# A change to a kernel

A Trainium2 kernel in raw Bass for eight cores. Each change is traced through the code before it is run; then its result is given, and at the end why.

## The inputs

From the reference program:

~~~python
D_MODEL = 2048
BATCH = 1
SEQ = 512
DEPTH = 1
DEC_BATCH = 1
DEC_SEQ = 64
PAST_LEN = 1024
CHUNK = 64
N_HEADS = D_MODEL // 256
HEAD_DIM = 128
D_ATTN = N_HEADS * HEAD_DIM
D_CONV = D_MODEL // 2
CONV_WIDTH = 31
Q_BLOCK = 128
EPS = 1e-6
D_IN = 4 * D_ATTN + N_HEADS + 3 * D_CONV + 2 * D_MODEL
kernel_name = "fox_conformer_gated_hybrid_stream_step"
_drawn_inputs = setup_inputs
def setup_inputs(seed: int = 0) -> dict:
    key = jax.random.key(seed)
    ks = jax.random.split(key, 24)
    n = jax.random.normal
    D = D_MODEL
    return {
        "x_prompt": n(ks[0], (BATCH, SEQ, D), jnp.float32),
        "x_sample": n(ks[1], (DEC_BATCH, DEC_SEQ, D), jnp.float32),
        "c_prompt": n(ks[2], (BATCH, D), jnp.float32),
        "c_sample": n(ks[3], (DEC_BATCH, D), jnp.float32),
        "cache_k": n(ks[4], (DEPTH, DEC_BATCH, PAST_LEN, N_HEADS, HEAD_DIM), jnp.float32),
        "cache_v": n(ks[5], (DEPTH, DEC_BATCH, PAST_LEN, N_HEADS, HEAD_DIM), jnp.float32),
        "cache_logf": jax.nn.log_sigmoid(3.0 + 0.5 * n(ks[6], (DEPTH, DEC_BATCH, PAST_LEN, N_HEADS), jnp.float32)),
        "state_conv": 0.5 * n(ks[7], (DEPTH, DEC_BATCH, CONV_WIDTH - 1, D_CONV), jnp.float32),
        "w_ada": 0.3 * D ** -0.5 * n(ks[8], (DEPTH, D, 3 * D), jnp.float32),
        "b_ada": 0.02 * n(ks[9], (DEPTH, 3 * D), jnp.float32),
        "norm_g": 1.0 + 0.05 * n(ks[10], (DEPTH, D), jnp.float32),
        "w_in": D ** -0.5 * n(ks[11], (DEPTH, D, D_IN), jnp.float32),
        "b_f": 3.0 + 0.5 * n(ks[12], (DEPTH, N_HEADS), jnp.float32),
        "q_norm_g": 1.0 + 0.05 * n(ks[13], (DEPTH, HEAD_DIM), jnp.float32),
        "k_norm_g": 1.0 + 0.05 * n(ks[14], (DEPTH, HEAD_DIM), jnp.float32),
        "conv_w": CONV_WIDTH ** -0.5 * n(ks[15], (DEPTH, CONV_WIDTH, D_CONV), jnp.float32),
        "conv_b": 0.02 * n(ks[16], (DEPTH, D_CONV), jnp.float32),
        "conv_ln_g": 1.0 + 0.05 * n(ks[17], (DEPTH, D_CONV), jnp.float32),
        "conv_ln_b": 0.02 * n(ks[18], (DEPTH, D_CONV), jnp.float32),
        "w_oa": D_ATTN ** -0.5 * n(ks[19], (DEPTH, D_ATTN, D), jnp.float32),
        "w_ob": D_CONV ** -0.5 * n(ks[20], (DEPTH, D_CONV, D), jnp.float32),
        "w_out": D ** -0.5 * n(ks[21], (DEPTH, D, D), jnp.float32),
    }
def setup_inputs(seed=0):
    import zlib
    import numpy as np
    out = dict(_drawn_inputs(seed))
    spreads = {}
    factors = {'cache_k': 8.0,
     'cache_v': 8.0,
     'cache_logf': 8.0,
     'state_conv': 3.671,
     'q_norm_g': 8.0,
     'conv_b': 8.0,
     'conv_ln_g': 27.187,
     'conv_ln_b': 64.0}
    for name, (base, spread) in spreads.items():
        noise = np.random.default_rng([zlib.crc32(name.encode()), seed]).standard_normal(out[name].shape)
        drawn = base * np.exp(spread * noise) if base else spread * noise
        out[name] = __import__('jax').numpy.asarray(drawn.astype(out[name].dtype))
    for name, factor in factors.items():
        out[name] = (out[name] * factor).astype(out[name].dtype)
    return out
~~~

## The kernel

This version passes the check below. Parts that the changes do not touch are left out, as marked.

~~~python
from contextlib import ExitStack
import concourse.bass as bass
from concourse import mybir
F32 = mybir.dt.float32
F32R = mybir.dt.float32r
ACT = mybir.ActivationFunctionType
ALU = mybir.AluOpType
AX = mybir.AxisListType
P = 128
D = 2048
KT = D // P
H = 8
DA = H * P
SEQ, NEW, PAST = 512, 64, 1024
# ... lines 15 to 17 left out
WIN = 512
# ... lines 19 to 23 left out
ST = WIN // P
CT = PAST // P
SHARED = WIN - NEW
PAST0 = PAST - SHARED
KEYS = WIN + PAST0
KEY_T = (KEYS + P - 1) // P
# ... lines 30 to 36 left out
UW = 1024
RING = 12
PARTS = 8
LANDED = RING - 4
LEAD_M = 4
LEAD_G = 4
LEAD = PARTS - 1
CW = 512
CK = UW // CW
HC = CW // P
PIECES = KT // CK
HEADS0 = 3
KV0 = 2 * HEADS0 + 1
KV0_W = KV0 * P
# ... lines 51 to 56 stand in the diff
F_ROWS = 48
B_KV, B_TURN, B_SC, B_SS = 2, 3, 4, 7
B_AV = B_SC + 2
B_K3 = KV0 - 1
B_F = 6
def make_plan():
    stream = []
# ... lines 64 to 72 stand in the diff
    def chunk(name, c):
        return [("chunk", name, c, q) for q in range(PIECES)]
    def mixed(kv, own, n):
        out = []
        for i, u in enumerate(own):
            out.append(u)
            if i * n // len(own) != (i + 1) * n // len(own):
                out.append(next(gates))
            if kv and i % (len(own) // 2) == len(own) // 2 - 1:
                out.append(kv.pop(0))
# ... lines 83 to 100 left out
    def at(engine, n, *stage):
        stages[engine].setdefault(n, []).append(stage)
    def pe(n, us, *stage):
        at("pe", n, *stage)
        busy[n] += us
    def ended(n):
        return sum(busy[:n + 1])
    def begins(us, n):
        m = n + 1
        while m < len(stream) - 1 and ended(m - 1) < ended(n) + us:
            m += 1
        return m
    def follows(us, n):
        m = n
# ... lines 115 to 121 stand in the diff
    at("act", n, "forget_exp")
    n = begins(4, n)
    at("dve", n, "forget_log")
    n = follows(6, n)
    pe(n, 2, "forget_sums")
    at("dve", n + 1, "bias")
# ... lines 128 to 131 left out
    bias = follows(4, n)
# ... lines 133 to 236 left out
    for j in range(KT // HC):
# ... lines 238 to 246 left out
        at("dve", where["out", j, PIECES - 1] + 1, "residual", j)
    return stream, stages
STREAM, PLAN = make_plan()
STEPS = len(STREAM) + 2
RAW_ONLY = ("ada", "gate")
SPLIT = {}
for _n, _u in enumerate(STREAM):
    if _u[0] not in RAW_ONLY:
# ... lines 255 to 260 stand in the diff
_n = FIRST
for _s in range(FIRST - 1, len(STREAM)):
    AHEAD[_s] = []
    while _n < len(STREAM) and (_s < FIRST and _n < FIRST + LEAD or _s >= FIRST and _n <= _s + LANDED
                                 and SPLIT.get(_n, 0) <= len([u for u in SPLIT if u <= _s]) - 1 + (LEAD if _s < FIRST_M else LEAD_M)):
        AHEAD[_s].append(_n)
        _n += 1
TWO_BANKS = len([u for u in STREAM[:WHERE["kv", H - 1, 1, KT // KV_K - 1]] if u[0] == "chunk" and u[3] == 0])
GATES = [u for u in STREAM if u[0] == "gate"]
CHUNKS = [u[1:3] for u in STREAM if u[0] == "chunk" and u[3] == 0]
TURNED = [s[1:] for n in range(STEPS) for s in PLAN["pe"].get(n, []) if s[0] == "turn"]
LAST_M = WHERE["chunk", "mb", KT // HC - 1, PIECES - 1]
def multiplied(n):
    return SPLIT[n] + 1
def chunk_done(name, c):
    return multiplied(WHERE["chunk", name, c, PIECES - 1])
def build(nc, a, o):
    ctx = ExitStack()
    with ctx:
        top = [((nc.sbuf_base + 63) // 64) * 64]
        def room(nbytes):
            at = top[0]
            top[0] += (nbytes + 31) // 32 * 32
            return at
        def place(name, shape, at, dt=F32):
            return nc.alloc_sbuf_tensor_at(name, shape, dt, offset=at)
        def sb(name, shape, dt=F32):
            n = 4
            for s in shape[1:]:
                n *= s
            return place(name, shape, room(n), dt)
# ... lines 292 to 298 stand in the diff
        x_t = place("x_t", [P, KT, WIN], x_at)
        h_lo = place("h_lo", [P, KT, WIN], x_at, F32R)
        top_was, top[0] = top[0], h_at
        x_own = sb("x_own", [OWN, D])
        b_gate = sb("b_gate", [OWN, D])
# ... lines 304 to 307 left out
        mg = sb("mg", [OWN, CW])
        mg_a = sb("mg_a", [OWN, CW])
# ... lines 310 to 313 left out
        ones = sb("ones", [P, P])
# ... lines 315 to 317 left out
        after = sb("after", [P, P])
# ... lines 319 to 321 left out
        c_silu = sb("c_silu", [P, KT])
# ... lines 323 to 334 left out
        shift_c = sb("shift_c", [P, KT])
        shift_s = sb("shift_s", [P, KT])
        scale_c = sb("scale_c", [P, KT])
# ... lines 338 to 363 left out
        ada_acc = place("ada_acc", [P, 2, 2, CW], gate_at)
# ... lines 365 to 367 left out
        rstd_x = place("rstd_x", [P, WIN], kv_at + 16 * WIN)
# ... lines 369 to 380 left out
        wf = place("wf", [P, KT, 32 + F_ROWS], pt_at + 4 * KT * H, F32R)
# ... lines 382 to 384 left out
        kn = place("kn", [P, WIN], kn_at)
        sq = place("sq", [P, WIN], kn_at + 4 * WIN)
        sq_lo = place("sq_lo", [P, WIN], kn_at + 4 * WIN, F32R)
        sq_hi = sb("sq_hi", [P, WIN], F32R)
        sq_c = place("sq_c", [P, H, OWN], kn_at)
        m_sig = place("m_sig", [OWN, 2, D], head_at)
        assert head_at + 4 * 2 * D <= kn_at
        ps = ctx.enter_context(nc.psum_tensor("ps", [P, 8, 512], F32))
        def sem(name):
            return ctx.enter_context(nc.semaphore(name))
        first_in, const_in, mask_landed, state_in = sem("first_in"), sem("const_in"), sem("mask_landed"), sem("state_in")
# ... lines 396 to 408 stand in the diff
        gp_done, gn_done, g_window, g_hi_ready, g_ready = sem("gp_done"), sem("gn_done"), sem("g_window"), sem("g_hi_ready"), sem("g_ready")
        chunk_read, turned, turn_read = sem("chunk_read"), sem("turned"), sem("turn_read")
        q_squared, q_summed, q_rooted, nat_ready = sem("q_squared"), sem("q_summed"), sem("q_rooted"), sem("nat_ready")
        qn_ready, sig_ready = sem("qn_ready"), sem("sig_ready")
        kinv_ready = sem("kinv_ready")
        sq_ready, sq_lo_ready, ss_done, root_ready, k_normed, kn_ready = (
            sem(n) for n in ("sq_ready", "sq_lo_ready", "ss_done", "root_ready", "k_normed", "kn_ready"))
        kv_kept, sel_ready, past_landed, pastv_landed = sem("kv_kept"), sem("sel_ready"), sem("past_landed"), sem("pastv_landed")
        sc_done, max_ready, exp_done = sem("sc_done"), sem("max_ready"), sem("exp_done")
        inv_ready, tr_done, pt_ready, av_done = sem("inv_ready"), sem("tr_done"), sem("pt_ready"), sem("av_done")
        attended, u_ready, conv_done, conv_tap = sem("attended"), sem("u_ready"), sem("conv_done"), sem("conv_tap")
        tail_ready = sem("tail_ready")
        m_ready, ya_turned, ya_hi_ready, ya_lo_ready = sem("m_ready"), sem("ya_turned"), sem("ya_hi_ready"), sem("ya_lo_ready")
        logf_stored, conv_stored, k_stored, v_stored, y_stored = (
            sem(n) for n in ("logf_stored", "conv_stored", "k_stored", "v_stored", "y_stored"))
        late_in, gate_summed, gate_ready = sem("late_in"), sem("gate_summed"), sem("gate_ready")
        sum_done, centred, sqc_ready = sem("sum_done"), sem("centred"), sem("sqc_ready")
        ln_rooted, ln_scaled, ln_silued, yb_ready = sem("ln_rooted"), sem("ln_scaled"), sem("ln_silued"), sem("yb_ready")
        yb_hi_ready, yb_lo_ready = sem("yb_hi_ready"), sem("yb_lo_ready")
        m_evac, mg_ready, mg_turned, mg_hi_ready, mg_lo_ready, y_mult, y_ready = (
            sem(n) for n in ("m_evac", "mg_ready", "mg_turned", "mg_hi_ready", "mg_lo_ready", "y_mult", "y_ready"))
# ... lines 430 to 438 stand in the diff
        def merge_gates(b, c):
            return m_sig[:, b, CW * c:CW * (c + 1)] if c else (z_sig, nat)[b][0:OWN]
        def turn_done(*use):
            return TURNED.index(use) + 1
        OWN_ROWS = OWN0 - (ST - 1) * P
        CONSTS = 16 * 9
        @block.sync
        def _(sp):
# ... lines 447 to 459 stand in the diff
                    sp.wait_ge(w_used, multiplied(n))
            def stage(what, t):
                if what == "past_k" and t < H:
                    if t:
# ... lines 464 to 483 left out
                if what == "store_k":
# ... lines 485 to 487 left out
                    sp.dma_start(o["k"][t], kn[:, OWN0:WIN]).then_inc(k_stored, 16)
            for g in range(4):
                sp.dma_start(x_t[:, 4 * g:4 * g + 4], a["x"][:, 4 * g:4 * g + 4]).then_inc(x_landed[g], 16)
            for n in range(2):
                load_piece(n)
            for dst, name in ((b_ada, "b_ada"), (norm_g, "norm_g"), (wf_in, "w_f"), (qk_g, "qk_g"), (b_f, "b_f"),
                              (valid_t, "valid_t"), (valid_u, "valid_u"), (fresh, "fresh"), (sel_col, "sel_col")):
# ... lines 495 to 502 stand in the diff
                    for dst, name in ((ln_gb, "ln_gb"), (conv_w, "conv_w"), (ext, "state")):
                        sp.dma_start(dst[:], a[name]).then_inc(state_in, 16)
                if n == LAST_M + RING + 1:
                    for rows in ROW_PARTS:
# ... lines 507 to 509 left out
                for s in PLAN["sp"].get(n - RING, []):
# ... lines 511 to 521 left out
        def _(pool):
# ... lines 523 to 528 left out
            pool.memset(wf[:].bitcast(F32), 0.0).then_inc(wf_zeroed, 1)
            pool.wait_ge(pool_step, 4)
            pool.affine_select(out=ident[:], in_=ident[:], compare_op=ALU.not_equal, fill=1.0, base=0,
                               pattern=[[-1, P]], channel_multiplier=1).then_inc(masks_ready, 1)
            pool.affine_select(out=upto[:], in_=ones[:], compare_op=ALU.is_ge, fill=0.0, base=0,
                               pattern=[[1, P]], channel_multiplier=-1).then_inc(masks_ready, 1)
            pool.affine_select(out=after[:], in_=ones[:], compare_op=ALU.is_gt, fill=0.0, base=0,
# ... lines 536 to 564 stand in the diff
                for w in range(W + 1):
                    if w < W:
                        if w >= 2:
                            pool.wait_ge(conv_done, W * c + w - 1)
                        elif c:
                            pool.wait_ge(conv_done, W * c)
                        pool.tensor_tensor(taps[:, w % 2], ext[:, four, w:w + OWN], conv_w[:, four, w:w + 1].broadcast_to([P, HC, OWN]),
                                           ALU.mult).then_inc(conv_tap, 1)
                    if w:
                        pool.wait_ge(conv_tap, W * c + w)
                        if w > 1:
                            pool.wait_ge(conv_done, W * c + w - 1)
                        pool.tensor_tensor(acc[:] if w < W else cv[:, four], taps[:, (w - 1) % 2],
                                           acc[:] if w > 1 else conv_w[:, four, W:W + 1].broadcast_to([P, HC, OWN]), ALU.add).then_inc(conv_done, 1)
# ... lines 579 to 589 stand in the diff
                if k % 4 == 0:
                    act.wait_ge(x_landed[k // 4], 16)
                if k >= 4:
                    act.wait_ge(sqx_used, max(1, k - 4))
                act.activation(sq_x[:, k % 4], x_t[:, k], ACT.Square).then_inc(sqx_ready, 1)
            act.wait_ge(masks_ready, 4)
            act.wait_ge(x_summed, 1)
            act.activation(rstd_x[:], ps[:, B_SS], ACT.Sqrt, scale=1.0 / D, bias=eps_c[:]).then_inc(rms_root, 1)
            act.wait_ge(const_in, CONSTS)
            act.wait_ge(wf_zeroed, 1)
            act.activation(wf[:, :, 32:32 + H], wf_in[:], ACT.Copy).then_inc(wf_hi_ready, 1)
            act.wait_ge(zeroed, 2)
            act.wait_ge(gp_done, 1)
# ... lines 603 to 618 stand in the diff
            act.wait_ge(w_used, multiplied(KV0_PIECES[-1]))
            act.wait_ge(xn_ready, KT)
            for h in range(HEADS0):
                act.activation(kv_raw[:, h, 0], ps[:, 2 * h], ACT.Copy).then_inc(k0_kept, 1)
            def stage(what, *arg):
                if what == "forget_exp":
# ... lines 625 to 627 left out
                    act.activation(e_f[:], e_f[:], ACT.Exp, scale=-1.0).then_inc(f_act, 1)
                    act.wait_ge(f_act, 2)
                    act.activation(e_f[:], e_f[:], ACT.Ln, bias=ones[:, 0:1]).then_inc(f_act, 1)
# ... lines 631 to 661 left out
                if what == "keep_kv":
                    h, v = arg
                    first = h == HEADS0 and v == 0
# ... lines 665 to 687 left out
                if what == "exp":
# ... lines 689 to 693 left out
                    act.activation(probs[0:OWN], ps[0:OWN, B_SC:B_SC + 3].rearrange("p b n -> p (b n)")[:, 0:KEYS], ACT.Exp,
                                   bias=stat_neg[0:OWN], accum_out=stat_sum[0:OWN]).then_inc(exp_done, 1)
# ... lines 696 to 720 left out
                if what == "merged_high":
                    j, = arg
                    act.wait_ge(mg_turned, j + 1)
                    act.activation(mg_hi[:, HC * j:HC * (j + 1)].rearrange("p j q -> p (j q)"), ps[:, B_SC + j % 2, 0:HC * OWN], ACT.Copy).then_inc(mg_hi_ready, 1)
            for n in range(FIRST, STEPS):
                for s in PLAN["act"].get(n, []):
                    stage(*s)
                for m in AHEAD.get(n, []):
                    if m in SPLIT:
                        hi(m)
        @block.vector
        def _(dve):
            steps = [0]
            def step(ins):
                ins.then_inc(dve_step, 1)
# ... lines 736 to 744 stand in the diff
                dve.wait_ge(*slot_landed(n))
# ... lines 746 to 768 stand in the diff
                if g == 0:
                    dve.tensor_copy(f_rows[:], sums).then_inc(f_rows_ready, 1)
                else:
                    dve.wait_ge(f_rows_ready, g)
                    dve.tensor_tensor(f_rows[:], f_rows[:], sums, ALU.add).then_inc(f_rows_ready, 1)
            def mods(g):
                dve.wait_ge(mod_cols, g + 1)
                two = slice(2 * g, 2 * g + 2)
                dve.tensor_tensor(shift_c[:, two], ps[:, B_SS, 0:2], b_ada[:, g, 0:2], ALU.add).then_inc(mod_read, 1)
                dve.wait_ge(mod_read, g + 1)
                step(dve.tensor_scalar(shift_s[:, two], shift_c[:, two], fresh[:], None, ALU.mult))
                step(dve.scalar_tensor_tensor(out=scale_c[:, two], in0=ps[:, B_SS, 2:4], scalar=1.0, in1=b_ada[:, g, 2:4], op0=ALU.add, op1=ALU.add))
                dve.tensor_tensor(scale_c[:, two], scale_c[:, two], norm_g[:, two], ALU.mult).then_inc(mod_ready, 1)
            for k in range(1, KT):
                dve.wait_ge(sqx_ready, k + 1)
                if k > 1:
# ... lines 785 to 823 stand in the diff
                    dve.wait_ge(zf_ready, 1)
                    dve.sem_inc(turn_read, 1)
                if what == "forget_log":
                    dve.wait_ge(f_act, 3)
                    dve.scalar_tensor_tensor(out=logf[:], in0=z_f[:], scalar=0.0, in1=e_f[:], op0=ALU.min, op1=ALU.subtract).then_inc(logf_ready, 1)
                    dve.wait_ge(logf_ready, 1)
                    dve.tensor_tensor(logf[:], logf[:], valid_t[:], ALU.mult).then_inc(logf_ready, 1)
                if what == "bias":
                    dve.wait_ge(gn_done, 1)
                    dve.wait_ge(g_ready, 2)
                    dve.scalar_tensor_tensor(out=g_full[:, 0:SHARED], in0=ps[0:H, B_SC, 0:SHARED], scalar=-1.0, in1=g_full[:, PAST0:PAST],
                                             op0=ALU.mult, op1=ALU.add).then_inc(g_window, 1)
# ... lines 836 to 902 left out
                if what == "k_inverse":
                    t, half = arg
# ... lines 905 to 1009 left out
            for n in range(FIRST, STEPS):
# ... lines 1011 to 1015 left out
                if STREAM[min(n + LEAD_G, len(STREAM) - 1)][0] == "gate":
                    gate(n + LEAD_G)
        @block.tensor
        def _(pe):
            pe.wait_ge(masks_ready, 4)
            pe.wait_ge(first_in, 32)
            for tt in range(CT):
                for t2 in range(tt, CT):
                    mm = pe.matmul(ps[0:H, tt // 4, P * (tt % 4):P * (tt % 4 + 1)], logf_past[:, t2], ones[:] if t2 > tt else after[:],
                                   start=(t2 == tt), stop=(t2 == CT - 1))
            mm.then_inc(gp_done, 1)
# ... lines 1027 to 1080 stand in the diff
                turns[0] += 1
                if what == "f":
                    pe.wait_ge(f_rows_ready, GROUPS)
                    pe.wait_ge(v0_kept, 2)
                    for st in range(ST):
                        half, first = st // 2, P * (st % 2)
                        for m in range(2):
                            row = 32 * half + H * m
                            mm = pe.matmul(ps[:, B_TURN, H * st:H * (st + 1)], f_rows[:, first:first + P], ident[0:F_ROWS, row:row + H], start=(m == 0), stop=(m == 1))
                elif what == "v":
# ... lines 1091 to 1094 left out
                    for st in range(ST):
                        mm = pe.transpose(ps[:, B_TURN, P * st:P * (st + 1)], kv_raw[:, i % HEADS0, 1, P * st:P * (st + 1)], ident[:])
                else:
                    rows = EXT if what == "u" else OWN
                    pe.wait_ge(nat_ready, NATS.index((what, i)) + 1)
                    for j in range(HC):
                        mm = pe.transpose(ps[:, B_TURN, rows * j:rows * (j + 1)], nat[0:rows, P * j:P * (j + 1)], ident[0:rows, 0:rows])
                mm.then_inc(turned, 1)
            def channel_sum(src, m):
                for c in range(H):
                    mm = pe.matmul(ps[:, B_SS, 0:OWN], ones[:], src[:, c], start=(c == 0), stop=(c == H - 1))
                mm.then_inc(sum_done, 1)
# ... lines 1107 to 1112 stand in the diff
                    for tt in range(ST):
                        for t2 in range(tt + 1):
                            mm = pe.matmul(ps[0:H, B_SC, P * tt:P * (tt + 1)], logf[:, t2], ones[:] if t2 < tt else upto[:], start=(t2 == 0), stop=(t2 == tt))
                    mm.then_inc(gn_done, 1)
                if what == "k_sum":
                    t, = arg
                    pe.wait_ge(sq_lo_ready, t + 1)
                    if t == 0:
                        pe.wait_ge(f_rows_ready, GROUPS)
# ... lines 1122 to 1125 left out
                if what == "scores":
# ... lines 1127 to 1143 left out
                    for b, at, n in banks:
                        mm = pe.matmul(ps[0:OWN, b, 0:n], qn[:, t], past_k[:, at - WIN:at - WIN + n] if at else kn[:], start=False, stop=True)
                    mm.then_inc(sc_done, 1)
                if what == "turn_probs":
                    t, = arg
                    pe.wait_ge(exp_done, t + 1)
                    for j in range(KEY_T):
                        n = min(P, KEYS - P * j)
                        mm = pe.transpose(ps[0:n, B_SC + j // 6, OWN * (j % 6):OWN * (j % 6 + 1)], probs[0:OWN, P * j:P * j + n], ident[0:OWN, 0:OWN])
                    mm.then_inc(tr_done, 1)
                if what == "values":
# ... lines 1155 to 1158 left out
                    for j in range(KEY_T):
                        n = min(P, KEYS - P * j)
                        mm = pe.matmul(ps[0:OWN, B_AV, 0:P], p_t[0:n, j], v_tok[:, j] if j < ST else past_v[0:n, j - ST], start=(j == 0), stop=(j == KEY_T - 1))
                    mm.then_inc(av_done, 1)
                if what == "turn_attended":
                    pe.wait_ge(attended, H)
                    for j in range(H):
                        mm = pe.transpose(ps[:, B_SC + j // HC, OWN * (j % HC):OWN * (j % HC + 1)], y_a[0:OWN, P * j:P * (j + 1)], ident[0:OWN, 0:OWN])
# ... lines 1167 to 1182 left out
                if what == "turn_merged":
# ... lines 1184 to 1189 left out
                    for i in range(HC):
                        mm = pe.transpose(ps[:, B_SC + j % 2, OWN * i:OWN * (i + 1)], mg[:, P * i:P * (i + 1)], ident[0:OWN, 0:OWN])
                    mm.then_inc(mg_turned, 1)
            def piece(n):
                kind, *arg = STREAM[n]
                pe.wait_ge(lo_ready, SPLIT[n] - len(KV0_PIECES) + 1)
                if kind == "kv":
# ... lines 1197 to 1201 left out
                    for kk in range(KV_K):
                        k = KV_K * r + kk
                        for m, (w, x) in enumerate(keys_first(n)):
                            mm = pe.matmul(ps[:, B_KV], w[:, P * kk:P * (kk + 1)], x[:, k], start=(k == 0 and m == 0), stop=(k == KT - 1 and m == 2))
                if kind == "chunk":
                    name, c, q = arg
                    first = EXT0 if name in ("gl", "gg") else OWN0
# ... lines 1209 to 1217 left out
                    for kk in range(CK):
                        k = CK * q + kk
                        for m, (x, w) in enumerate(frames_first(n, (h_hi, h_lo))):
                            mm = pe.matmul(ps[0:WIN - first, chunk_bank(name, c)], x[:, k, first:WIN], w[:, CW * kk:CW * (kk + 1)],
                                           start=(k == 0 and m == 0), stop=(k == KT - 1 and m == 2))
                if kind in ("pa", "pb"):
# ... lines 1224 to 1233 left out
                    for kk in range(CK):
                        k = CK * r + kk
                        for m, (x, w) in enumerate(frames_first(n, (yb_hi, yb_lo) if b else (ya_hi, ya_lo))):
                            mm = pe.matmul(ps[0:OWN, 2 * (j % 2) + b], x[:, k], w[:, CW * kk:CW * (kk + 1)],
                                           start=(k == 0 and m == 0), stop=(k == H - 1 and m == 2))
                if kind == "out":
# ... lines 1240 to 1246 left out
                    for kk in range(CK):
                        k = CK * q + kk
                        for m, (x, w) in enumerate(frames_first(n, (mg_hi, mg_lo))):
                            mm = pe.matmul(ps[0:OWN, B_F + j % 2], x[:, k], w[:, CW * kk:CW * (kk + 1)],
# ... lines 1251 to 1260 left out
def kernel(**inp):
# ... lines 1262 to 1266 left out
    of, at = {}, 0
# ... lines 1268 to 1276 left out
    def weights(piece):
# ... lines 1278 to 1282 left out
        if kind == "gate":
            k, half = arg
# ... lines 1285 to 1294 left out
    kv0 = np.concatenate([of["kv"[v]][:, P * h:P * (h + 1)] for h in range(HEADS0 + 1) for v in range(2)][:KV0], 1)
# ... lines 1296 to 1315 left out
    for core in range(CORES):
# ... lines 1317 to 1362 left out
~~~

## The check

Each version is built for the chip and then run in the instruction-level simulator with its race detector on. The run must end, and the outputs must be finite and agree with the reference within bounds. A version can fail by a data race, a semaphore race, a deadlock, NaN or inf, wrong values, a read of memory that it has not written, or a refusal by the build. The simulator fills memory that was never written with NaN and refuses most reads of bytes that still belong to an earlier tile.

## Change 1, to the kernel above

~~~diff
--- before.py
+++ after.py
@@ -51,6 +51,9 @@
 KV_K = UW // P
 PASS_US = 0.213
 GROUPS = KT // 2
+DIRECT = {0: (0, 2, 4, 6), 1: (0,)}
+SCALED = {g: (1, 5, 6) for g in range(2, GROUPS)}
+NORMED = ((0, 1, 2, 3, 4, 5), (6, 7), (8, 9), (10, 11), (12, 13), (14, 15), (), ())
 ROW_PARTS = (slice(0, 64), slice(64, OWN))
 F_AT = 256
 F_HALF = WIN // 2
@@ -64,9 +67,8 @@
     for g in range(GROUPS):
         for q in range(PIECES):
             stream.append(("ada", g, q))
-            ready = (1, 4) if g > 1 else (4, 6)
-            if g and q in ready:
-                stream.append(("kv0", g - 1, ready.index(q)))
+            if g and q in (0, 3):
+                stream.append(("kv0", g - 1, (0, 3).index(q)))
     stream += [("kv0", GROUPS - 1, i) for i in range(2)]
     first = len(stream)
     gates = iter([("gate", k, half) for k in range(KT) for half in range(D // UW)])
@@ -115,7 +117,10 @@
         while m < len(stream) - 1 and ended(m) < ended(n - 1) + us:
             m += 1
         return m
-    n = first + 1
+    n = first + 3
+    pe(n, 0.5, "forget_last")
+    at("dve", n + 1, "forget_added")
+    n += 2
     pe(n, 1, "turn", "f", 0)
     at("dve", n + 1, "forget_z")
     n = begins(0.5, n)
@@ -255,6 +260,21 @@
         SPLIT[_n] = len(SPLIT)
 WHERE = {u: n for n, u in enumerate(STREAM)}
 KV0_PIECES = [n for n, u in enumerate(STREAM) if u[0] == "kv0"]
+RAW = {}
+for _n, _u in enumerate(STREAM):
+    if _u[0] != "kv0":
+        RAW[_n] = len(RAW)
+RAW_PIECES = list(RAW)
+ADA_SCALED = [(g, q) for g in range(GROUPS) for q in SCALED.get(g, ())]
+ADA_DIRECT = [(g, q) for g in range(GROUPS) for q in DIRECT.get(g, ())]
+def ada_steps(g, q):
+    done = 0
+    for gg in range(g + 1):
+        for qq in range(PIECES if gg < g else q + 1):
+            if qq in DIRECT.get(gg, ()):
+                continue
+            done += 1 if qq in SCALED.get(gg, ()) else CK
+    return done
 FIRST = KV0_PIECES[-1] + 1
 FIRST_M = WHERE["chunk", "ma", 0, 0]
 AHEAD = {}
@@ -292,7 +312,9 @@
         w_at = room(4 * RING * UW)
         w_raw = place("w_raw", [P, RING, UW], w_at)
         w_lo = place("w_lo", [P, RING, UW], w_at, F32R)
-        w_hi = sb("w_hi", [P, PARTS, UW], F32R)
+        parts_at = room(4 * PARTS * UW)
+        w_hi = place("w_hi", [P, PARTS, UW], parts_at, F32R)
+        w_kv = place("w_kv", [P, PARTS, UW], parts_at)
         h_at = room(4 * KT * WIN)
         x_at = room(4 * KT * WIN)
         h_hi = place("h_hi", [P, KT, WIN], h_at, F32R)
@@ -396,13 +418,14 @@
         x_landed = [sem(f"x_landed{g}") for g in range(4)]
         w_landed = [sem(f"w_landed{r}") for r in range(RING)]
         hi_ready, lo_ready, w_used = sem("hi_ready"), sem("lo_ready"), sem("w_used")
-        kv0_lo_ready, gate_step = sem("kv0_lo_ready"), sem("gate_step")
+        kv0_landed = [sem(f"kv0_landed{i}") for i in range(PARTS)]
+        gate_step, ada_scaled, ada_direct = sem("gate_step"), sem("ada_scaled"), sem("ada_direct")
         masks_ready, pool_step, zeroed = sem("masks_ready"), sem("pool_step"), sem("zeroed")
         silu_c, sqx_ready, sqx_used = sem("silu_c"), sem("sqx_ready"), sem("sqx_used")
         x_summed = sem("x_summed")
         rms_root, rstdx_ready, xn_ready = sem("rms_root"), sem("rstdx_ready"), sem("xn_ready")
         ada_step, mod_cols, mod_read, mod_ready = sem("ada_step"), sem("mod_cols"), sem("mod_read"), sem("mod_ready")
-        h_ready, h_hi_ready, h_lo_ready, h_lo_last = sem("h_ready"), sem("h_hi_ready"), sem("h_lo_ready"), sem("h_lo_last")
+        h_ready, h_hi_ready, h_lo_ready = sem("h_ready"), sem("h_hi_ready"), sem("h_lo_ready")
         wf_zeroed, wf_hi_ready, wf_ready, f_done, qgs_ready = sem("wf_zeroed"), sem("wf_hi_ready"), sem("wf_ready"), sem("f_done"), sem("qgs_ready")
         k0_kept, v0_kept, f_rows_ready = sem("k0_kept"), sem("v0_kept"), sem("f_rows_ready")
         zf_ready, f_act, logf_ready = sem("zf_ready"), sem("f_act"), sem("logf_ready")
@@ -430,9 +453,9 @@
         dve_step = sem("dve_step")
         block = ctx.enter_context(nc.Block())
         def slot_landed(n):
-            return w_landed[n % RING], 16 * (n // RING + 1)
-        def width(n):
-            return KV0_W if STREAM[n][0] == "kv0" else UW
+            return w_landed[RAW[n] % RING], 16 * (RAW[n] // RING + 1)
+        def kv0_at(n):
+            return SPLIT[n] % PARTS
         def chunk_bank(name, c):
             i = CHUNKS.index((name, c))
             return i % 2 if i < TWO_BANKS else (i - TWO_BANKS) % 3
@@ -447,13 +470,22 @@
             sp.dma_start(c_in[:], a["c"]).then_inc(first_in, 16)
             sp.dma_start(logf_past[:], a["logf_past"]).then_inc(first_in, 16)
             def load_piece(n):
-                src = a["w_kv0"][KV0_PIECES.index(n)] if n in KV0_PIECES else a["w"][n - len([m for m in KV0_PIECES if m < n])]
-                sp.dma_start(w_raw[:, n % RING, 0:width(n)], src).then_inc(slot_landed(n)[0], 16)
+                if n in KV0_PIECES:
+                    if SPLIT[n] >= PARTS:
+                        sp.wait_ge(w_used, SPLIT[n] - PARTS + 1)
+                    sp.dma_start(w_kv[:, kv0_at(n), 0:KV0_W], a["w_kv0"][KV0_PIECES.index(n)]).then_inc(kv0_landed[kv0_at(n)], 16)
+                    return
+                if RAW[n] >= RING:
+                    wait_used(RAW_PIECES[RAW[n] - RING])
+                sp.dma_start(w_raw[:, RAW[n] % RING], a["w"][RAW[n]]).then_inc(slot_landed(n)[0], 16)
             def wait_used(n):
                 kind, *arg = STREAM[n]
                 if kind == "ada":
                     g, q = arg
-                    sp.wait_ge(ada_step, KT * g + CK * (q + 1))
+                    if (g, q) in ADA_DIRECT:
+                        sp.wait_ge(ada_direct, ADA_DIRECT.index((g, q)) + 1)
+                    else:
+                        sp.wait_ge(ada_step, ada_steps(g, q))
                 elif kind == "gate":
                     sp.wait_ge(gate_step, GATES.index(STREAM[n]) + 1)
                 else:
@@ -495,8 +527,6 @@
                 sp.dma_start(dst[:], a[name]).then_inc(const_in, 16)
             sp.dma_start(mask_in[64:65, :], a["mask"]).then_inc(mask_landed, 16)
             for n in range(2, len(STREAM)):
-                if n >= RING:
-                    wait_used(n - RING)
                 if n == FIRST + PARTS:
                     stage("past_k", 0)
                     stage("past_v", 0)
@@ -536,29 +566,6 @@
                                pattern=[[-1, P]], channel_multiplier=1).then_inc(masks_ready, 1)
             pool.affine_select(out=causal[:], in_=causal[:], compare_op=ALU.is_ge, fill=MASKED, base=0,
                                pattern=[[-1, P]], channel_multiplier=1).then_inc(masks_ready, 1)
-            def x_normed(k):
-                pool.tensor_tensor(x_t[:, k], x_t[:, k], rstd_x[:], ALU.mult).then_inc(xn_ready, 1)
-            pool.wait_ge(rstdx_ready, 1)
-            for k in range(4):
-                x_normed(k)
-            def weights_low(k):
-                n = WHERE["kv0", k // 2, k % 2]
-                pool.wait_ge(hi_ready, SPLIT[n] + 1)
-                pool.tensor_tensor(w_lo[:, n % RING, 0:KV0_W], w_raw[:, n % RING, 0:KV0_W], w_hi[:, SPLIT[n] % PARTS, 0:KV0_W].bitcast(F32),
-                                   ALU.subtract).then_inc(kv0_lo_ready, 1)
-            def hidden_low(k):
-                pool.wait_ge(h_hi_ready, k + 1)
-                pool.tensor_tensor(h_lo[:, k], x_t[:, k], h_hi[:, k].bitcast(F32), ALU.subtract).then_inc(h_lo_ready, 1)
-            for g in range(GROUPS):
-                weights_low(2 * g)
-                if g < GROUPS - 1:
-                    hidden_low(2 * g)
-                    hidden_low(2 * g + 1)
-                if 2 * g + 4 < KT:
-                    x_normed(2 * g + 4)
-                weights_low(2 * g + 1)
-                if 2 * g + 4 < KT:
-                    x_normed(2 * g + 5)
             for c in range(H // HC):
                 pool.wait_ge(u_ready, c + 1)
                 four = slice(HC * c, HC * (c + 1))
@@ -579,11 +586,10 @@
         @block.scalar
         def _(act):
             def hi(n):
-                s, w = SPLIT[n], width(n)
+                s = SPLIT[n]
                 act.wait_ge(*slot_landed(n))
-                if s >= PARTS:
-                    act.wait_ge(w_used, s - PARTS + 1)
-                act.activation(w_hi[:, s % PARTS, 0:w], w_raw[:, n % RING, 0:w], ACT.Copy).then_inc(hi_ready, 1)
+                act.wait_ge(w_used, s - PARTS + 1)
+                act.activation(w_hi[:, s % PARTS], w_raw[:, RAW[n] % RING], ACT.Copy).then_inc(hi_ready, 1)
             act.wait_ge(first_in, 32)
             act.activation(c_silu[:], c_in[:], ACT.Silu).then_inc(silu_c, 1)
             for k in range(KT):
@@ -603,16 +609,32 @@
             act.activation(g_rows[0:H, WIN:KEYS], ps[0:H, 0:2].rearrange("p b n -> p (b n)")[:, 0:PAST0], ACT.Copy).then_inc(g_hi_ready, 1)
             act.wait_ge(mask_landed, 16)
             act.activation(g_rows[64:65, :], mask_in[64:65, :], ACT.Copy).then_inc(g_ready, 1)
-            for g in range(GROUPS):
-                hi(WHERE["kv0", g, 0])
-                act.wait_ge(mod_ready, g + 1)
-                for k in (2 * g, 2 * g + 1):
-                    act.wait_ge(xn_ready, k + 1)
-                    for slots, shift in ((slice(0, SHARED), shift_s), (slice(SHARED, WIN), shift_c)):
-                        act.activation(x_t[:, k, slots], x_t[:, k, slots], ACT.Identity, scale=scale_c[:, k:k + 1], bias=shift[:, k:k + 1]).then_inc(h_ready, 1)
-                    act.wait_ge(h_ready, 2 * k + 2)
-                    act.activation(h_hi[:, k], x_t[:, k], ACT.Copy).then_inc(h_hi_ready, 1)
-                hi(WHERE["kv0", g, 1])
+            def scaled(g, q):
+                if (g, q) not in ADA_SCALED:
+                    return
+                n = WHERE["ada", g, q]
+                act.wait_ge(*slot_landed(n))
+                for kk in range(CK):
+                    k = CK * q + kk
+                    w = w_raw[:, RAW[n] % RING, CW * kk:CW * (kk + 1)]
+                    act.activation(w, w, ACT.Copy, scale=c_silu[:, k:k + 1]).then_inc(ada_scaled, 1)
+            def hidden(k):
+                act.wait_ge(mod_ready, k // 2 + 1)
+                act.wait_ge(xn_ready, k + 1)
+                for slots, shift in ((slice(0, SHARED), shift_s), (slice(SHARED, WIN), shift_c)):
+                    act.activation(x_t[:, k, slots], x_t[:, k, slots], ACT.Identity, scale=scale_c[:, k:k + 1], bias=shift[:, k:k + 1]).then_inc(h_ready, 1)
+            def hidden_high(k):
+                act.wait_ge(h_ready, 2 * k + 2)
+                act.activation(h_hi[:, k], x_t[:, k], ACT.Copy).then_inc(h_hi_ready, 1)
+            for g in range(1, GROUPS + 1):
+                scaled(g, 1)
+                hidden(2 * g - 2)
+                hidden(2 * g - 1)
+                hidden_high(2 * g - 2)
+                scaled(g, 4)
+                hidden_high(2 * g - 1)
+                scaled(g, 5)
+                scaled(g, 6)
             for n in AHEAD[FIRST - 1]:
                 if n in SPLIT:
                     hi(n)
@@ -736,9 +758,9 @@
                 steps[0] += 1
                 dve.wait_ge(dve_step, steps[0])
             def lo(n):
-                s, w = SPLIT[n], width(n)
-                dve.wait_ge(hi_ready, s + 1)
-                dve.tensor_tensor(w_lo[:, n % RING, 0:w], w_raw[:, n % RING, 0:w], w_hi[:, s % PARTS, 0:w].bitcast(F32), ALU.subtract).then_inc(lo_ready, 1)
+                s = SPLIT[n]
+                dve.wait_ge(hi_ready, s - KT + 1)
+                dve.tensor_tensor(w_lo[:, RAW[n] % RING], w_raw[:, RAW[n] % RING], w_hi[:, s % PARTS].bitcast(F32), ALU.subtract).then_inc(lo_ready, 1)
             def gate(n):
                 i = GATES.index(STREAM[n])
                 _, k, half = STREAM[n]
@@ -746,23 +768,44 @@
                 dst = gate_acc[:, UW * half:UW * (half + 1)]
                 if k == 0:
                     dve.wait_ge(mod_cols, GROUPS)
-                    ins = dve.tensor_scalar(dst, w_raw[:, n % RING], c_silu[:, k:k + 1], None, ALU.mult)
+                    ins = dve.tensor_scalar(dst, w_raw[:, RAW[n] % RING], c_silu[:, k:k + 1], None, ALU.mult)
                 else:
                     dve.wait_ge(gate_step, i + 1 - D // UW)
-                    ins = dve.scalar_tensor_tensor(out=dst, in0=w_raw[:, n % RING], scalar=c_silu[:, k:k + 1], in1=dst, op0=ALU.mult, op1=ALU.add)
+                    ins = dve.scalar_tensor_tensor(out=dst, in0=w_raw[:, RAW[n] % RING], scalar=c_silu[:, k:k + 1], in1=dst, op0=ALU.mult, op1=ALU.add)
                 ins.then_inc(gate_step, 1)
+            added = {g: [] for g in range(GROUPS)}
             def ada(g, q):
-                n = WHERE["ada", g, q]
+                if (g, q) in ADA_DIRECT:
+                    return
+                n, first = WHERE["ada", g, q], not added[g]
+                before, acc_g = ada_steps(g, q - 1), ada_acc[:, g % 2]
+                added[g].append(q)
+                if (g, q) in ADA_SCALED:
+                    dve.wait_ge(ada_scaled, CK * (ADA_SCALED.index((g, q)) + 1))
+                    dve.wait_ge(ada_step, before)
+                    dst = acc_g.rearrange("p i c -> p (i c)")
+                    dve.tensor_tensor(dst, dst, w_raw[:, RAW[n] % RING], ALU.add).then_inc(ada_step, 1)
+                    return
                 dve.wait_ge(*slot_landed(n))
                 for kk in range(CK):
                     k = CK * q + kk
-                    dst, w = ada_acc[:, g % 2, k % 2], w_raw[:, n % RING, CW * kk:CW * (kk + 1)]
-                    if k < 2:
+                    dst, w = acc_g[:, kk], w_raw[:, RAW[n] % RING, CW * kk:CW * (kk + 1)]
+                    if first:
+                        if g >= 2 and kk == 0:
+                            dve.wait_ge(mod_cols, g - 1)
                         ins = dve.tensor_scalar(dst, w, c_silu[:, k:k + 1], None, ALU.mult)
                     else:
-                        dve.wait_ge(ada_step, KT * g + k - 1)
+                        after_scaled = (g, q - 1) in ADA_SCALED
+                        dve.wait_ge(ada_step, before if after_scaled else before - 1 + kk)
                         ins = dve.scalar_tensor_tensor(out=dst, in0=w, scalar=c_silu[:, k:k + 1], in1=dst, op0=ALU.mult, op1=ALU.add)
                     ins.then_inc(ada_step, 1)
+            def x_normed(k):
+                dve.wait_ge(rstdx_ready, 1)
+                dve.tensor_tensor(x_t[:, k], x_t[:, k], rstd_x[:], ALU.mult).then_inc(xn_ready, 1)
+            def hidden_low(k):
+                dve.wait_ge(h_hi_ready, k + 1)
+                dve.wait_ge(w_used, multiplied(KV0_PIECES[k]))
+                dve.tensor_tensor(h_lo[:, k], x_t[:, k], h_hi[:, k].bitcast(F32), ALU.subtract).then_inc(h_lo_ready, 1)
             def f_added(g):
                 dve.wait_ge(f_done, g + 1)
                 sums = ps[0:F_ROWS, B_SS, F_AT:F_AT + F_HALF]
@@ -785,39 +828,55 @@
                     dve.wait_ge(sqx_used, k - 1)
                 dve.tensor_tensor(rstd_x[:], rstd_x[:] if k > 1 else sq_x[:, 0], sq_x[:, k % 4], ALU.add).then_inc(sqx_used, 1)
             dve.wait_ge(silu_c, 1)
-            for g in range(GROUPS):
+            for q in range(4):
+                ada(0, q)
+            dve.wait_ge(rms_root, 1)
+            dve.reciprocal(rstd_x[:], rstd_x[:]).then_inc(rstdx_ready, 1)
+            for k in NORMED[0][:2]:
+                x_normed(k)
+            for q in range(4, PIECES):
+                ada(0, q)
+            for k in NORMED[0][2:]:
+                x_normed(k)
+            for g in range(1, GROUPS):
                 for q in range(PIECES):
                     ada(g, q)
-                    if g == 0 and q == 4:
-                        dve.wait_ge(rms_root, 1)
-                        dve.reciprocal(rstd_x[:], rstd_x[:]).then_inc(rstdx_ready, 1)
-                    if g == 0 and q == 6:
+                    if g == 1 and q == 1:
+                        mods(0)
+                    if g == 1 and q == 2:
                         dve.wait_ge(const_in, CONSTS)
                         dve.tensor_scalar(q_gs[:], qk_g[:, 0:1], SCALE, None, ALU.mult).then_inc(qgs_ready, 1)
                         dve.wait_ge(wf_hi_ready, 1)
                         dve.tensor_tensor(wf[:, :, 32 + H:32 + 2 * H], wf_in[:], wf[:, :, 32:32 + H].bitcast(F32), ALU.subtract).then_inc(wf_ready, 1)
-                    if g == 1 and q == 0:
                         dve.wait_ge(g_hi_ready, 1)
                         step(dve.tensor_copy(g_full[:].rearrange("p (b n) -> p b n", b=2), ps[0:H, 0:2]))
                         dve.tensor_tensor(g_rows[32:32 + H, WIN:KEYS], g_full[:, 0:PAST0], g_rows[0:H, WIN:KEYS].bitcast(F32), ALU.subtract).then_inc(g_ready, 1)
-                    if g and q == 1:
+                    if g > 1 and q == 2:
                         mods(g - 1)
-                    if g >= 2 and q == 6:
-                        f_added(g - 2)
+                    if g > 1 and q == 4:
+                        hidden_low(2 * g - 4)
+                        hidden_low(2 * g - 3)
+                    if g > 2 and q == 5:
+                        f_added(g - 3)
+                for k in NORMED[g]:
+                    x_normed(k)
             mods(GROUPS - 1)
-            for k in (KT - 2, KT - 1):
-                dve.wait_ge(h_hi_ready, k + 1)
-                dve.tensor_tensor(h_lo[:, k], x_t[:, k], h_hi[:, k].bitcast(F32), ALU.subtract).then_inc(h_lo_last, 1)
-            f_added(GROUPS - 2)
+            hidden_low(KT - 4)
+            hidden_low(KT - 3)
+            f_added(GROUPS - 3)
             for n in AHEAD[FIRST - 1]:
                 if n in SPLIT:
                     lo(n)
-            f_added(GROUPS - 1)
+            hidden_low(KT - 2)
+            hidden_low(KT - 1)
+            f_added(GROUPS - 2)
             dve.wait_ge(w_used, multiplied(KV0_PIECES[-1]))
             dve.wait_ge(xn_ready, KT)
             for h in range(HEADS0):
                 dve.tensor_copy(kv_raw[:, h, 1], ps[:, 2 * h + 1]).then_inc(v0_kept, 1)
             def stage(what, *arg):
+                if what == "forget_added":
+                    f_added(GROUPS - 1)
                 if what == "forget_z":
                     dve.wait_ge(turned, turn_done("f", 0))
                     dve.tensor_tensor(z_f[:], ps[:, B_TURN, 0:ST * H].rearrange("p (s h) -> p s h", h=H), b_f[:], ALU.add).then_inc(zf_ready, 1)
@@ -1027,54 +1086,69 @@
             pe.wait_ge(sqx_used, KT - 1)
             pe.matmul(ps[:, B_SS], ones[:], rstd_x[:], start=True, stop=True).then_inc(x_summed, 1)
             def keys_first(n):
-                hi, lo = w_hi[:, SPLIT[n] % PARTS], w_lo[:, n % RING]
+                hi, lo = w_hi[:, SPLIT[n] % PARTS], w_lo[:, RAW[n] % RING]
                 return ((hi, h_hi), (hi, h_lo), (lo, h_hi))
             def frames_first(n, parts):
-                hi, lo = w_hi[:, SPLIT[n] % PARTS], w_lo[:, n % RING]
+                hi, lo = w_hi[:, SPLIT[n] % PARTS], w_lo[:, RAW[n] % RING]
                 return ((parts[0], hi), (parts[1], hi), (parts[0], lo))
+            def mod_direct(g, q):
+                n = WHERE["ada", g, q]
+                pe.wait_ge(*slot_landed(n))
+                if (g, q) == ADA_DIRECT[0]:
+                    pe.wait_ge(silu_c, 1)
+                    pe.wait_ge(rms_root, 1)
+                elif q == DIRECT[g][0]:
+                    pe.wait_ge(mod_ready, g)
+                for m in range(4):
+                    for kk in range(CK):
+                        k = CK * q + kk
+                        mm = pe.matmul(ps[:, B_SS, m:m + 1], w_raw[:, RAW[n] % RING, CW * kk + P * m:CW * kk + P * (m + 1)], c_silu[:, k:k + 1],
+                                       start=(q == DIRECT[g][0] and m == 0 and kk == 0), stop=False)
+                mm.then_inc(ada_direct, 1)
             def mod_sums(g):
-                pe.wait_ge(ada_step, KT * (g + 1))
-                if g:
-                    pe.wait_ge(mod_ready, g)
-                else:
-                    pe.wait_ge(rms_root, 1)
-                if g >= 2:
-                    pe.wait_ge(f_rows_ready, g - 1)
+                pe.wait_ge(ada_step, ada_steps(g, PIECES - 1))
+                pe.wait_ge(mod_ready, g) if g else pe.wait_ge(rms_root, 1)
+                if g >= 3:
+                    pe.wait_ge(f_rows_ready, g - 2)
                 for m in range(4):
                     for i in range(2):
-                        mm = pe.matmul(ps[:, B_SS, m:m + 1], ada_acc[:, g % 2, i, P * m:P * (m + 1)], ones[:, 0:1], start=(i == 0), stop=(i == 1))
+                        mm = pe.matmul(ps[:, B_SS, m:m + 1], ada_acc[:, g % 2, i, P * m:P * (m + 1)], ones[:, 0:1], start=(g not in DIRECT and m == 0 and i == 0), stop=(m == 3 and i == 1))
                 mm.then_inc(mod_cols, 1)
+            def forget_logits(g):
+                if g == 0:
+                    pe.wait_ge(wf_ready, 1)
+                else:
+                    pe.wait_ge(f_rows_ready, g)
+                pe.wait_ge(h_lo_ready, 2 * g + 2)
+                for kf in (2 * g, 2 * g + 1):
+                    for m, x in enumerate((h_hi, h_lo)):
+                        for half in range(2):
+                            at = 32 * (1 - half)
+                            mm = pe.matmul(ps[0:F_ROWS, B_SS, F_AT:F_AT + F_HALF], wf[:, kf, at:at + F_ROWS], x[:, kf, F_HALF * half:F_HALF * (half + 1)],
+                                           start=(kf == 2 * g and m == 0 and half == 0), stop=(kf == 2 * g + 1 and m == 1 and half == 1))
+                mm.then_inc(f_done, 1)
+            for q in DIRECT[0]:
+                mod_direct(0, q)
             mod_sums(0)
             for k in range(KT):
                 g, i = k // 2, k % 2
-                n = WHERE["kv0", g, i]
-                pe.wait_ge(kv0_lo_ready, k + 1)
+                n = KV0_PIECES[k]
                 if k == 0:
+                    for q in DIRECT[1]:
+                        mod_direct(1, q)
                     pe.wait_ge(g_ready, 2)
-                if g < GROUPS - 1:
-                    pe.wait_ge(h_lo_ready, k + 1)
-                else:
-                    pe.wait_ge(h_lo_last, i + 1)
+                pe.wait_ge(kv0_landed[kv0_at(n)], 16 * (SPLIT[n] // PARTS + 1))
+                pe.wait_ge(h_ready, 2 * k + 2)
                 for j in range(KV0):
-                    if i and j == (KV0 // 2 if g else 0) and g < GROUPS - 1:
+                    if i and j == 1 and g < GROUPS - 1:
                         mod_sums(g + 1)
-                    for m, (w, x) in enumerate(keys_first(n)):
-                        mm = pe.matmul(ps[:, j], w[:, P * j:P * (j + 1)], x[:, k], start=(k == 0 and m == 0), stop=(k == KT - 1 and m == 2))
+                    mm = pe.matmul(ps[:, j], w_kv[:, kv0_at(n), P * j:P * (j + 1)], x_t[:, k], start=(k == 0), stop=(k == KT - 1))
                 mm.then_inc(w_used, 1)
-                if i:
-                    if k == 1:
-                        pe.wait_ge(wf_ready, 1)
-                    if g < GROUPS - 1:
-                        pe.wait_ge(mod_ready, g + 2)
-                    else:
-                        pe.wait_ge(f_rows_ready, g)
-                    for kf in (k - 1, k):
-                        for m, x in enumerate((h_hi, h_lo)):
-                            for half in range(2):
-                                at = 32 * (1 - half)
-                                mm = pe.matmul(ps[0:F_ROWS, B_SS, F_AT:F_AT + F_HALF], wf[:, kf, at:at + F_ROWS], x[:, kf, F_HALF * half:F_HALF * (half + 1)],
-                                               start=(kf < k and m == 0 and half == 0), stop=(kf == k and m == 1 and half == 1))
-                    mm.then_inc(f_done, 1)
+                if i and g:
+                    forget_logits(g - 1)
+            def keys_first(n):
+                hi, lo = w_hi[:, SPLIT[n] % PARTS], w_lo[:, RAW[n] % RING]
+                return ((hi, h_hi), (hi, h_lo), (lo, h_hi))
             turns = [0]
             def turn(what, i):
                 pe.wait_ge(turn_read, turns[0])
@@ -1107,6 +1181,8 @@
             def stage(what, *arg):
                 if what == "turn":
                     turn(*arg)
+                if what == "forget_last":
+                    forget_logits(GROUPS - 1)
                 if what == "forget_sums":
                     pe.wait_ge(logf_ready, 2)
                     pe.wait_ge(k0_kept, HEADS0)
~~~

### Trace

**Step 1. Hunks in order.**
- Constants: `DIRECT`, `SCALED`, `NORMED` choose who handles each ada piece and when x is normed.
- Stream: kv0 pieces follow ada q 0 and 3. Stages `forget_last`, `forget_added` are new.
- `RAW` numbers the non-kv0 pieces; `ada_steps` counts `ada_step`.
- `w_kv` (F32) shares `parts_at` with `w_hi`.
- Semaphores: `kv0_landed[8]`, `ada_scaled`, `ada_direct` added; `kv0_lo_ready`, `h_lo_last` removed.
- SP: kv0 pieces load to `w_kv`; the waits move into `load_piece`.
- Pool: `x_normed`, `weights_low`, `hidden_low` removed.
- ACT: `scaled`, `hidden`, `hidden_high`.
- DVE: new `ada`, `x_normed`, `hidden_low`, and a new order.
- PE: `mod_direct`, `mod_sums`, `forget_logits`, one fp32 kv0 pass over `w_kv` and `x_t`, all mod and forget sums in bank `B_SS`.

**Step 2. Do the `ada_step` counts agree?** CK = 1024/512 = 2 and PIECES = 8. Group 0: q 0,2,4,6 are direct, q 1,3,5,7 give 2 each, so 8. Group 1: q 0 direct, seven pieces give 14, total 22. Group 2: q 1,5,6 give 1 each, five give 2, so 13, total 35. First trip (0,1): `first` is true and writes both halves. Trip (0,3): before = 2, waits 1 then 2, each the prior write of its half. Middle (2,1): waits `ada_step` 24 and `ada_scaled` 2; (2,2): `after_scaled`, waits 25. Last (7,7) waits the count left by (7,6). Reuse of `ada_acc[:, g % 2]` is held by `dve.wait_ge(mod_cols, g - 1)`. Counts agree.

**Step 3. Can SP overwrite a raw slot early?** RAW 16 = (2,0) goes to slot 4 and waits for RAW 4 = (0,4), which is direct: `ada_direct` ≥ 3. RAW 20 waits for (1,0): `ada_direct` ≥ 5. For scaled pieces the DVE add follows ACT's in-place write through `ada_scaled`, and SP waits on the add. `c_silu` reaches ACT's `scaled(2, 1)` through `mod_ready` 1, itself after DVE's `silu_c` wait. Covered.

**Step 4. Is `w_kv` safe against loads and against `w_hi`?** Piece s = 8 reloads slot 0 after `w_used` ≥ 1; s = 15 after ≥ 8. The first `hi`, s = 16, writes slot 0 after `w_used` ≥ 9, which is after s = 8. s = 22 waits 15. PE waits `kv0_landed` 16 then 32. `lo` waits `s - KT + 1`: 1 at s = 16, matching that kv0 pieces no longer bump `hi_ready`. Both counts hold.

**Step 5. Who writes `x_t` and `h_lo`, and when?** They share bytes. PE reads `x_t[:, k]` after `h_ready` 2k+2; `hidden_low(k)` overwrites after `h_hi_ready` k+1 and `w_used` k+1. For k = 0, 7 and 15 the overwrite follows both readers. `xn_ready` is 6 after group 0 and 8 after group 1, and ACT at g needs 2g. `h_lo[14]`, `h_lo[15]` are first needed late: `forget_logits(7)` at first+3 waits `h_lo_ready` 16. The order of the first stream pieces is partly left out; a chunk reaches k = 14 only at its q = 7, past first+3.

**Step 6. Could the engines wait in a circle?** DVE group 2 at q 2 runs `mods(1)`, needing `mod_sums(1)` in PE k = 1, which needs ada group 1 and `h_ready`; ACT's `hidden(1)` needs `mods(0)` at DVE g = 1, q 1. DVE g = 3 q 5 runs `f_added(0)`, needing `forget_logits(0)` at PE k = 3, which needs `h_lo_ready` 2 from DVE g = 2 q 4. `mod_sums(3)` then needs `f_rows_ready` 1. At the tail, `lo` up to s = 22 needs PE k = 14, which needs only ACT's `h_ready`. No circle appears.

**Step 7. PSUM bits in `B_SS`.** `mod_direct` starts once, m = 0 kk = 0; later columns find their bits cleared and overwrite. `mod_sums` for g ≥ 2 starts once at m = 0, i = 0. Between `mod_direct(1, 0)` and `mod_sums(1)` no forget group runs, since `forget_logits(0)` sits at k = 3. As the Trainium skill's PSUM page states, `first_mm` clears bits, not data, so finished mod columns survive a forget start. Accumulated values stay right.

**Step 8. But who orders DVE's reads of `B_SS` against forget writes?** The removed lines were `pe.wait_ge(mod_ready, g + 2)` before the forget matmuls. Now `forget_logits(g)` waits only `wf_ready` or `f_rows_ready` g, plus `pe.wait_ge(h_lo_ready, 2 * g + 2)`.

Run PE k = 3: at j = 1 `mod_sums(2)` writes columns 0..3 and increments `mod_cols` to 3. Six kv0 matmuls follow, then `forget_logits(0)` writes `ps[0:48, B_SS, 256:512]`. Its `h_lo_ready` 2 came from DVE g = 2, q = 4.

DVE's `mods(2)`, which reads `ps[:, B_SS, 0:2]` and `ps[:, B_SS, 2:4]`, runs at g = 3 after q = 2, that is, later than that increment. Does k = 3's own wait help? `h_ready` 8 leads to `hidden(3)`, `mod_ready` 2, `mods(1)`. That stops one group short. `wf_ready` is from g = 1. Nothing makes PE wait for `mod_ready` 3.

**Step 9. Does this repeat, and is it a true conflict?** Middle trip k = 7: `mod_sums(4)`, then `forget_logits(2)` waiting `f_rows_ready` 2 and `h_lo_ready` 6, both done in DVE g = 4; `mods(4)` is at g = 5. Trip k = 13: `forget_logits(5)` waits for DVE g = 7 q 4/q 5; `mods(7)` comes after the group loop. Unordered again. At k = 15 `hidden_low(12..13)` follow `mods(7)`, so that one is ordered.

The bytes differ, columns 0–3 against 256–511, yet partitions 0–47 lie in quadrants 0 and 1, which DVE also reads. The PSUM page states that a TensorE write and a VectorE read on one bank × quadrant collide even at disjoint columns. In time they are close: DVE does two `x_normed` and three ada pieces before `mods(2)`, while PE does six fp32 512-column matmuls before the forget group.

**Step 10. Other `B_SS` pairs.** `f_added(g-3)` against `mod_sums(g)` is held by `f_rows_ready` g-2 for g ≥ 3. `mods(g-1)` against `mod_sums(g)` is held by `mod_ready` g. `forget_logits(7)` comes after `f_rows_ready` 7. Only the pair of step 8 is open.

**Step 11. Weighing.** The values, counts and progress hold on the printed lines. The one fault found is PE's forget matmuls writing bank `B_SS` with no order against DVE's `mods` reads of it, six times from k = 3 to k = 13. The overlap depends on timing unless the detector goes by ordering alone. The forecast is a race reported on the PSUM bank, with a pass as the alternative if only overlapping bytes or actual coincidence counts.

Verdict before the run: it fails with a data race (chance of passing: 30 in 100).

### Result

The version failed with a data race.

~~~text
PsumBankConflict: PSUM bank conflict (core 0): DVE READ(ps) and the earlier PE WRITE(ps) both use PSUM bank 7, partitions 0-31, and nothing orders them: the earlier instruction is PE instruction #135 and engine DVE is only synchronized with PE instructions through #123.
Prior Instruction I-3960 :  PE Matmult out=[dt.float32@ps_set+3840:[[4096, 48], [1, 256]]] in=[dt.float32r@h_hi_53_set+768:[[8192, 128], [1, 256]], dt.float32r@wf_129_set+80:[[1280, 128], [1, 48]]] start_tensor_calc=False stop_tensor_calc=False tile_size=(128, 64) tile_position=(0, 0) 
Current Instruction I-2548 : DVE TensorTensor wait:S[mod_cols]>=3 out=[dt.float32@shift_c_87_set+4:[[16, 128], [1, 2]]] in=[dt.float32@ps_set+3584:[[4096, 128], [1, 2]], dt.float32@b_ada_75_set+8:[[32, 128], [1, 2]]] op=AluOpType.add  update:S[mod_read]++1
~~~

## Trying a fix

Step 8 found this. DVE's READ, `mods(2)` with `mod_cols` >= 3, hits bank 7, columns 0-1; PE #135 is `forget_logits(0)`, kf = 1, half = 1, columns 256-511. DVE knows PE only through #123, the end of `mod_sums(2)`. The forget group must wait for `mod_ready` g + 3, capped at `GROUPS`.

~~~diff
--- before.py
+++ after.py
@@ -1121,4 +1121,5 @@
                     pe.wait_ge(f_rows_ready, g)
                 pe.wait_ge(h_lo_ready, 2 * g + 2)
+                pe.wait_ge(mod_ready, min(g + 3, GROUPS))
                 for kf in (2 * g, 2 * g + 1):
                     for m, x in enumerate((h_hi, h_lo)):
~~~

`mods(g + 2)` raises `mod_ready` to g + 3 after its reads of the bank, so all six open pairs close. The new risk is a circle: DVE reaches `mods(g + 2)` needing at most `f_done` g (5 for `mods(7)`), `w_used` 2g + 2 and `mod_cols` g + 3, all raised before PE's new wait. SP's kv0 reloads also need only earlier counts. A hidden fault, such as `h_lo[14]` read by an early kv piece in left-out lines, remains the main doubt. Chance of passing: 82 in 100.

The patched version passed the check.

The pass confirms that the added wait closes all six open pairs and that no circle or miscount follows; the patched version was not run on a chip. It cures the fault. It gives up the overlap of each forget group with DVE's work before `mods(g + 2)`. At g = 6 and 7 the wait adds no order. The forecast's doubt about `h_lo[14]` was a guess at left-out lines; the check reported nothing there.

## Why change 1 failed

The rule, from the PSUM page of the Trainium skill: a TensorE write and a VectorE read on one bank and quadrant must be ordered, disjoint columns included. Before the change, `pe.wait_ge(mod_ready, g + 2)` stood before the forget matmuls; the change dropped it while moving them one group later. On a chip an actual overlap raises `PSUM_COLLISION` and can return wrong data; whether the two coincide there is not run.

The trace in hindsight. The forecast of a race was right, and step 8 decided it: "Nothing makes PE wait for `mod_ready` 3".

Step 11's doubt is settled: the detector goes by ordering, at disjoint columns. Step 5 partly rests on left-out stream lines; the patched version passed with them. Step 6's "needs only ACT's `h_ready`" leaves out PE's `kv0_landed` wait at k = 14; that load itself waits for `w_used` ≥ 7, far earlier, so the step's conclusion stands.

To carry over. When matmuls that share a PSUM bank and quadrant with another engine's reads or writes are moved, recompute the waits between the two engines: columns that do not overlap give no protection within a bank and quadrant.
